# A change to a kernel

A Trainium2 kernel in raw Bass. Each change is traced through the code before it is run; then its result is given, and at the end why.

## The inputs

From the reference program:

~~~python
D_MODEL = 1024
BATCH = 1
SEQ = 1024
DEPTH = 1
DEC_BATCH = 8
DEC_SEQ = 1
PAST_LEN = 8192
PAGE_SIZE = 128
D_MIX = D_MODEL
C_A = D_MIX // 2
C_B = D_MIX - C_A
HEAD_A = 64
H_A = C_A // HEAD_A
LORA_DECAY = 32
LORA_AAA = 32
LORA_GATE = 96
N_SHIFT = 3 * C_A + LORA_DECAY + LORA_AAA + LORA_GATE
N_IN = N_SHIFT + 2 * C_B
SPLIT_A = (C_A, 2 * C_A, 3 * C_A, 3 * C_A + LORA_DECAY, 3 * C_A + LORA_DECAY + LORA_AAA)
CONV_W = 4
LRU_BLOCKS = 8
LRU_BW = C_B // LRU_BLOCKS
LRU_C = 8.0
N_GROUPS = 4
EXP_PER_GROUP = 4
N_EXPERTS = N_GROUPS * EXP_PER_GROUP
TOP_K = 2
D_EXPERT = 256
ALPHA = (2 * DEPTH) ** 0.25
BETA = (8 * DEPTH) ** -0.25
LN_EPS = 1e-5
GN_EPS = 64e-5
kernel_name = "hymba_rwkv7_rglru_hmoe_deepnorm_step"
~~~

The reference program's inputs, by name, type and shape:

~~~text
x_prompt: float32 [1, 1024, 1024]
x_sample: float32 [8, 1, 1024]
c_prompt: float32 [1, 1024]
c_sample: float32 [8, 1024]
state_wkv: float32 [1, 8, 8, 64, 64]
state_shift: float32 [1, 8, 1024]
state_conv: float32 [1, 8, 3, 512]
state_lru: float32 [1, 8, 512]
w_ada: float32 [1, 1024, 6144]
b_ada: float32 [1, 6144]
w_in: float32 [1, 1024, 2720]
mu_shift: float32 [1, 1696]
w0: float32 [1, 512]
w_decay_up: float32 [1, 32, 512]
a0: float32 [1, 512]
w_a_up: float32 [1, 32, 512]
w_g_up: float32 [1, 96, 512]
k_k: float32 [1, 512]
k_a: float32 [1, 512]
r_k: float32 [1, 8, 64]
lnx_gain: float32 [1, 512]
lnx_bias: float32 [1, 512]
conv_w: float32 [1, 4, 512]
conv_b: float32 [1, 512]
w_rgate: float32 [1, 8, 64, 64]
b_rgate: float32 [1, 512]
w_igate: float32 [1, 8, 64, 64]
b_igate: float32 [1, 512]
lru_lambda: float32 [1, 512]
w_out: float32 [1, 1024, 1024]
ln1_gain: float32 [1, 1024]
ln1_bias: float32 [1, 1024]
w_router_group: float32 [1, 1024, 4]
b_router_group: float32 [1, 4]
w_router_expert: float32 [1, 1024, 16]
b_router_expert: float32 [1, 16]
w_exp_gate: float32 [1, 16, 1024, 256]
w_exp_up: float32 [1, 16, 1024, 256]
w_exp_down: float32 [1, 16, 256, 1024]
ln2_gain: float32 [1, 1024]
ln2_bias: float32 [1, 1024]
~~~

## The kernel

This version passes the check below. Parts that the changes do not touch are left out, as marked.

~~~python
from contextlib import ExitStack
import numpy as np
import concourse.bass as bass
from concourse import mybir
ALU = mybir.AluOpType
ACT = mybir.ActivationFunctionType
F32 = mybir.dt.float32
I32 = mybir.dt.int32
U32 = mybir.dt.uint32
AX_X = mybir.AxisListType.X
P = 128
D_MODEL = 1024
KC = D_MODEL // P
SEQ = 1024
DEC = 8
NTOK = SEQ + DEC
NCOL = NTOK + DEC
NJ = 4
HEAD = 64
CHUNK = 64
HALF = 512
GRP = 256
PAD = 3
# ... lines 24 to 30 left out
MOD0 = 8
# ... lines 32 to 44 left out
def build(nc, x_all, c_t, shift_t, wkv0, conv0, lru0, state_conv, w_ada, b_ada, w_in, w_lo, prm, mu_lo,
# ... lines 46 to 52 left out
    with ExitStack() as ctx:
        def sb(name, shape, stack=ctx):
# ... lines 55 to 57 left out
        ps = ctx.enter_context(nc.psum_tensor("ps", [P, 8, 512], F32))
        arena = ctx.enter_context(nc.sbuf_tensor("arena", [P, ARENA], F32))
        at = [0]
        def take(n):
            at[0] += n
            assert at[0] <= ARENA
            return arena[:, at[0] - n:at[0]]
# ... lines 65 to 68 left out
        yT = v3(take(KC * NTOK), KC)
        modT = v3(take(48 * 9), 48)
        ident = take(P)
        blk_ones = take(P)
# ... lines 73 to 78 left out
        before = take(P)
# ... lines 80 to 90 left out
        S = v3(take(2 * P), 2)
# ... lines 92 to 97 left out
        psm = take(3 * NJ * DEC).rearrange("p (q j b) -> p q j b", q=3, j=NJ)
        pgs = v3(take(NJ * DEC), NJ)
        pxs = v3(take(NJ * DEC), NJ)
        base = at[0]
# ... lines 102 to 112 left out
        mod_mm = sem("mod_mm")
        mod_out = sem("mod_out")
# ... lines 115 to 123 left out
        win_out = sem("win_out")
        lora_shifted = sem("lora_shifted")
        lora_tanh = sem("lora_tanh")
        lora_ready = sem("lora_ready")
        outs = sem("outs")
# ... lines 129 to 136 stand in the diff
                   "dt_out", "ak_out", "de_out", "tok_out", "akv_out", "d2_out", "d4_out", "d8_out",
                   "p1_out", "p2_out", "p3_out", "nt_out", "f_out", "z0_out", "f2_out", "z1_out",
# ... lines 139 to 142 left out
        SAMP = {}
# ... lines 144 to 188 left out
        y_ready = sem("y_ready")
        y_stored = [sem(f"y_stored{i}") for i in range(2)]
# ... lines 191 to 197 stand in the diff
        wa_up = take(512)[0:64]
        g_up = take(512)[0:96]
# ... lines 200 to 212 stand in the diff
                o = g * GB
                self.c0 = g * GRP
                self.b = 4 * g
                def take(n):
                    nonlocal o
                    o += n
                    return grpb[:, o - n:o]
# ... lines 220 to 240 left out
                return ps[:, self.b + i, :]
        grp = [Grp(0), Grp(1)]
# ... lines 243 to 250 stand in the diff
        lgt = v3(take(9 * 20), 9)
        rt_a = [v3(take(9 * 4), 9) for _ in range(8)]
        rt_s = [take(9) for _ in range(8)]
        pos1, pos2, pp1, pp2, psn = (take(9) for _ in range(5))
# ... lines 255 to 284 left out
        s_vr, s_sa, s_yr = (take(32) for _ in range(3))
        s_yrow = take(P)[0:32]
# ... lines 287 to 293 stand in the diff
        uu = v3(take(4 * P), 4)
        tcmp = v3(take(STEPS * NEXP), STEPS)
        at[0] = late
        exgu = [v3(arena[:, yT_at + 4096 * b:yT_at + 4096 * (b + 1)], KC) for b in range(2)]
        exdn = [v3(arena[:, 2048 * b:2048 * (b + 1)], 2) for b in range(2)]
        xg = v3(take(2 * D_MODEL), 2)
        xgt = [v3(take(D_MODEL), KC) for _ in range(2)]
# ... lines 301 to 307 left out
        V, A, T, G = nc.vector, nc.scalar, nc.tensor, nc.gpsimd
        HV = {**h, **g_, **samp}
        ROWS2 = (16, 32, 24, 40)
        def pcol(q, j):
            return par[:, q, j:j + 1]
        D_W0, D_A0, D_OKA, D_RG, D_IG, D_ML, D_NML, D_TMP = range(8)
        def dcol(q, j):
            return der[:, q, j:j + 1]
        @block.sync
        def _(sp):
            sp.dma_start(cs, c_t).then_inc(ld_cs, 16)
            for dst, src in ((par, prm), (mu_wa, mu_lo[0:64]), (mu_gd, mu_lo[64:160]), (bada, b_ada),
                             (wa_up, w_wa_up), (g_up, w_g_up)):
                sp.dma_start(dst, src).then_inc(ld_const, 16)
# ... lines 322 to 325 left out
            def load_mod(n):
                if n >= 2:
                    sp.wait_ge(mod_mm, n - 1)
# ... lines 329 to 337 left out
            sp.dma_start(hT[:, :, NTOK:NCOL], shift_t).then_inc(ld_prev, 16)
            for n in range(3):
                sp.dma_start(win[:, n % 3, :], w_in[n]).then_inc(ld_win[n % 3], 16)
# ... lines 341 to 343 left out
            for n in range(3, 5 * NJ):
                sp.wait_ge(win_mm, 3 * (n - 3 + 2) + 3)
                sp.dma_start(win[:, n % 3, :], w_in[n]).then_inc(ld_win[n % 3], 16)
            sp.wait_ge(win_mm, 3 * (5 * NJ + 2))
            sp.wait_ge(outs, 16 * 5)
            for k in range(KC):
                sp.dma_start(wout[:, k, :], w_out[k]).then_inc(ld_wout, 16)
            sp.wait_ge(HV["half_done"], 2 * NJ)
# ... lines 352 to 368 left out
            for i, (r0, rt) in enumerate(TILES):
# ... lines 370 to 372 left out
                if i == 6:
                    sp.wait_ge(outs, 16 * 8)
                    sp.wait_ge(ld_late, 16 * 10)
                    sp.dma_start(rows_s[0:DEC], mod_scr[:, 1:9, :].rearrange("n b c -> b n c")).then_inc(ld_late, 16)
# ... lines 377 to 395 left out
        def _(pool):
            def link(ins):
                chain_p.on(ins)
                pool.wait_ge(chain_p.sem, chain_p.n)
# ... lines 400 to 411 left out
            for n in range(2):
                for dst, src in ((rg, w_rg), (ig, w_ig)):
                    r0 = slice(64 * n, 64 * n + 64)
                    pool.dma_start(dst[r0, :, r0], src[:, r0, :].rearrange("j c d -> c j d")).then_inc(ld_samp, 16)
# ... lines 416 to 440 left out
            link(G.iota(iota_t, [[P, STEPS + 1]], base=0, channel_multiplier=0, allow_small_or_imprecise_dtypes=True))
            link(G.iota(tok_id, [[P, 9]], base=0, channel_multiplier=1, allow_small_or_imprecise_dtypes=True))
            select(valid[:, 8:9], [[1, 1]], ALU.is_ge, DEC - 1, -1)
            select(tok_id[:, 8:9], [[1, 1]], ALU.is_ge, DEC - 1, -1)
            G.tensor_scalar(blk_mean, blk_ones, 1.0 / HEAD, None, ALU.mult).then_inc(consts_ready, 1)
            pool.wait_ge(ht_dve, 9)
            pool.wait_ge(ht_act, 8)
# ... lines 448 to 454 stand in the diff
            pool.dma_start(s_Sf, wkv0).then_inc(ld_samp, 16)
            pool.dma_start(s_conv, conv0).then_inc(ld_samp, 16)
            pool.dma_start(s_lru0, lru0).then_inc(ld_samp, 16)
            pool.dma_start(wkvp_o.rearrange("j p v -> p j v"), sfin).then_inc(outs, 16)
# ... lines 459 to 478 left out
            pool.wait_ge(outs, 16 * 7)
            pool.wait_ge(*SAMP["s_y"])
            pool.dma_start(wkvs_o, s_Sf).then_inc(outs, 16)
# ... lines 482 to 487 left out
            pool.wait_ge(outs, 16 * 8)
            pool.dma_start(lru_o, lru_last).then_inc(outs, 16)
# ... lines 490 to 508 left out
            pool.wait_ge(outs, 16 * 9)
        @block.tensor
        def _(pe):
            bank = [ps[:, i, :] for i in range(8)]
            pe.wait_ge(silu_ready, 1)
            def mod_mms(n, bank_):
                pe.wait_ge(ld_ada[n % 2], 16 * (n // 2 + 1))
                for m in range(2):
                    for k in range(KC):
                        mm = T.matmul(ps[:, bank_, 16 * m:16 * m + 9], ada[n % 2][:, k, P * m:P * m + P],
                                      csg[:, k, :], start=(k == 0), stop=(k == KC - 1))
                mm.then_inc(mod_mm, 1)
# ... lines 521 to 523 left out
            pe.wait_ge(mod_out, MOD0)
# ... lines 525 to 531 left out
                                      xn[i][0:rt, P * k:P * k + P], ident[0:rt, 0:rt])
                tr_.then_inc(xn_turned, 1)
# ... lines 534 to 540 stand in the diff
                    for k in range(KC):
                        mm = T.matmul(ps[0:rows, c, 0:w], lhs(k), hT[:, k, c0:c0 + w],
                                      start=(k == 0), stop=(k == KC - 1))
# ... lines 544 to 552 stand in the diff
            pe.wait_ge(ld_const, 16 * 6)
            pe.wait_ge(ld_samp, 16 * 4)
# ... lines 555 to 585 stand in the diff
                                yield hh, a, slice(HEAD * hh, HEAD * hh + HEAD)
                    def stage(g, name, waits, products):
                        gi = 2 * it + g
                        for w in waits:
                            pe.wait_ge(HV[w], gi + 1)
                        for out, lhs, rhs in products:
                            mm = T.matmul(out, lhs, rhs, start=True, stop=True)
# ... lines 593 to 611 left out
                    for g in range(2):
                        q = grp[g]
                        pe.wait_ge(HV["ak_out"], 2 * it + g + 1)
# ... lines 615 to 667 left out
                    for g in range(2):
# ... lines 669 to 677 left out
                        for n in range(4):
# ... lines 679 to 690 left out
                            t_ = slice(P * a + HEAD * c, P * a + HEAD * c + HEAD)
                            T.matmul(q.bank(1)[:, t_], S[:, n % 2, :], q.rh[:, t_], start=False,
# ... lines 693 to 698 stand in the diff
            pe.wait_ge(HV["half_done"], 2 * NJ)
            for n in range(4):
                mm = T.transpose(bank[0][0:9 * KC, P * n:P * n + P],
                                 modT[:, ROWS2[n]:ROWS2[n] + KC, :].rearrange("p k b -> p (k b)"), ident)
            mm.then_inc(row_mm, 1)
            for b_, lhs, rhs in ((4, wa_up[0:32], pwa[0:32]), (5, wa_up[32:64], pwa[32:64]), (6, g_up, pgd)):
# ... lines 705 to 833 left out
        def _(act):
            def link(ins):
                chain_a.on(ins)
                act.wait_ge(chain_a.sem, chain_a.n)
            act.wait_ge(ld_cs, 16)
            A.activation(csg, cs, ACT.Tanh, scale=0.5).then_inc(cond_tanh, 1)
# ... lines 840 to 843 left out
            A.activation(der[:, D_TMP, :], der[:, D_TMP, :], ACT.Ln, bias=ones[:, 0:1]).then_inc(lam_ln, 1)
            for i, (r0, rt) in enumerate(TILES):
# ... lines 846 to 848 left out
                A.activation(sd[0:rt], mv[0:rt, 1:2], ACT.Sqrt, bias=eps[0:rt, 0:1]).then_inc(sd_ready, 1)
            act.wait_ge(mod_out, MOD0)
            for i, (r0, rt) in enumerate(TILES):
                if i < 8:
                    act.wait_ge(xn_turned, i + 1)
                    for k in range(4, 8):
# ... lines 855 to 871 stand in the diff
            A.activation(pwa[0:32, PAD:PAD + NTOK], pwa[0:32, PAD:PAD + NTOK], ACT.Tanh).then_inc(lora_tanh, 1)
            A.activation(pgd[:, PAD:PAD + NTOK], pgd[:, PAD:PAD + NTOK], ACT.Tanh, scale=0.5).then_inc(lora_tanh, 1)
            act.wait_ge(params_ready, 1)
# ... lines 875 to 910 stand in the diff
                    def two(g, b):
                        return ps[:, 4 * g + b:4 * g + b + 2, :].rearrange("p b x -> p (b x)")
                    for g in range(2):
                        q = grp[g]
                        act.wait_ge(HV["turned"], 2 * it + g + 1)
                        A.activation(q.vb, q.bank(3), ACT.Copy)
                        A.activation(q.kflat, q.bank(2)[:, 256:512], ACT.Copy)
                        A.activation(q.z_flat[:, 0:256], q.bank(2)[:, 0:256], ACT.Copy).then_inc(HV["tok_out"], 1)
# ... lines 919 to 931 left out
                    for g in range(2):
                        q = grp[g]
                        act.wait_ge(state_mm, 4 * (2 * it + g + 1))
                        A.activation(Y[:, q.c0:q.c0 + GRP], q.bank(1)[:, 0:GRP], ACT.Copy).then_inc(HV["y_out"], 1)
                    act.wait_ge(HV["centred"], it + 1)
                    A.activation(tmp, Y, ACT.Square).then_inc(HV["ysq_ready"], 1)
                    act.wait_ge(HV["var_mm"], it + 1)
                    A.activation(eP, ps[:, 1, :], ACT.Sqrt, bias=eps[:, 1:2]).then_inc(HV["gsd_ready"], 1)
            def tile_act(dst, src, f, scale, bias):
                for j in range(NJ):
                    s_ = dcol(scale, j) if isinstance(scale, int) else scale
                    last = A.activation(dst[:, j, :], src(j), f, scale=s_, bias=dcol(bias, j))
# ... lines 944 to 949 left out
            A.activation(s_g, ps[:, 6, 0:SN].rearrange("p (j b) -> p j b", j=NJ), ACT.Copy).then_inc(SAMP["s_wa"][0], 1)
# ... lines 951 to 954 left out
            tile_act(s_tr, lambda j: s_tr[:, j, :], ACT.Exp, D_NML, D_NML).then_inc(SAMP["s_lexp"][0], 1)
            act.wait_ge(*SAMP["s_lam"])
            A.activation(s_vecs[:, 1], s_lam, ACT.Exp).then_inc(SAMP["s_w"][0], 1)
            act.wait_ge(*SAMP["s_norm"])
            A.activation(s_t.rearrange("p j b -> p (j b)"), ps[:, 4, 0:SN], ACT.Sqrt).then_inc(SAMP["s_nrm"][0], 1)
            act.wait_ge(*SAMP["s_q"])
            A.activation(s_t2, s_t2, ACT.Sqrt).then_inc(SAMP["s_mult"][0], 1)
            A.activation(s_mu, pgs, ACT.Gelu_apprx_tanh).then_inc(SAMP["s_gelu"][0], 1)
            def h2t_copy(i):
# ... lines 964 to 967 left out
                for n in range(2):
                    last = A.activation(h2t[:, 4 * n:4 * n + 4, 0:rt],
                                        ps[:, 4 + n, :].rearrange("p (k t) -> p k t", k=4)[:, :, 0:rt], ACT.Copy)
                last.then_inc(h2t_out, 1)
            for i, (r0, rt) in enumerate(TILES):
                if i == 6:
                    act.wait_ge(*SAMP["s_cent"])
                    A.activation(s_t, s_y, ACT.Square).then_inc(SAMP["s_sqr"][0], 1)
                if i == 8:
                    h2t_copy(7)
                    act.wait_ge(*SAMP["s_var"])
                    A.activation(s_t1.rearrange("p j b -> p (j b)"), ps[:, 7, 0:SN], ACT.Sqrt,
                                 bias=eps[:, 1:2]).then_inc(SAMP["s_gsd"][0], 1)
                act.wait_ge(var_ready, 9 + 2 * i + 1)
                A.activation(sd[0:rt], mv[0:rt, 1:2], ACT.Sqrt, bias=eps[0:rt, 0:1]).then_inc(sd_ready, 1)
                act.wait_ge(var_ready, 9 + 2 * i + 2)
                A.activation(sd[0:rt], mv[0:rt, 1:2], ACT.Sqrt, bias=eps[0:rt, 0:1]).then_inc(sd_ready, 1)
# ... lines 985 to 988 left out
            A.activation(rt_a[0], rt_a[0], ACT.Exp).then_inc(ex_ready, 1)
            act.wait_ge(lg2_ready, 1)
            A.activation(rt_s[3], rt_s[3], ACT.Exp).then_inc(ex2_ready, 1)
            act.wait_ge(route_ready, 1)
            def rows_copy(s, b):
                act.wait_ge(xg_turned, s + 1)
                A.activation(xgt[b].rearrange("p k t -> p (k t)"), ps[:, 0:2, :].rearrange("p b x -> p (b x)"),
                             ACT.Copy).then_inc(xgt_out, 1)
# ... lines 997 to 999 left out
            def hidden_copy(s, b):
                act.wait_ge(hid_turned, s + 1)
                A.activation(hidt[b].rearrange("p c t -> p (c t)"), ps[:, 4 + b, 0:DEXP], ACT.Copy).then_inc(hidt_out, 1)
# ... lines 1003 to 1023 left out
            for i, (r0, rt) in enumerate(TILES):
                act.wait_ge(var_ready, 27 + i + 1)
                A.activation(sd[0:rt], mv[0:rt, 1:2], ACT.Sqrt, bias=eps[0:rt, 0:1]).then_inc(sd_ready, 1)
# ... lines 1027 to 1031 left out
        def _(dve):
            def link(ins):
                chain_v.on(ins)
                dve.wait_ge(chain_v.sem, chain_v.n)
            def done(ins, s_, n):
                ins.then_inc(s_, 1)
                dve.wait_ge(s_, n)
            TT, TS, STT = V.tensor_tensor, V.tensor_scalar, V.scalar_tensor_tensor
# ... lines 1040 to 1058 left out
            def mod_rows(n):
                dve.wait_ge(mod_mm, n + 1)
                src = ps[:, n, 0:32].rearrange("p (m b) -> p m b", m=2)[:, :, 0:9]
                TT(modT[:, 2 * n:2 * n + 2, :], src, bada[:, 2 * n:2 * n + 2].unsqueeze(2).to_broadcast([P, 2, 9]),
                   ALU.add).then_inc(mod_out, 1)
            def ht_tile(i):
                r0, rt = TILES[i]
                dve.wait_ge(xn_turned, i + 1)
                if i < 8:
                    for k in range(4):
                        last = TS(hT[:, k, r0:r0 + rt], ps[:, 2 * (i % 4), P * k:P * k + P],
                                  modT[:, 8 + k, 0:1], modT[:, k, 0:1], ALU.mult, ALU.add)
                else:
                    for b_ in range(2):
                        src = ps[:, 2 * (i % 4) + b_, :].rearrange("p (k t) -> p k t", k=4)[:, :, 0:DEC]
                        dst = hT[:, 4 * b_:4 * b_ + 4, SEQ:NTOK]
                        link(TT(dst, src, modT[:, 8 + 4 * b_:12 + 4 * b_, 1:9], ALU.mult))
                        last = TT(dst, dst, modT[:, 4 * b_:4 * b_ + 4, 1:9], ALU.add)
                last.then_inc(ht_dve, 1)
# ... lines 1078 to 1086 left out
            dve.wait_ge(mod_out, MOD0)
# ... lines 1088 to 1093 left out
            S0, S1 = PAD + SEQ, PAD + NTOK
            dve.wait_ge(win_out, 6)
            for b_, mu, rows in ((pwa, mu_wa, 64), (pgd, mu_gd, 96)):
                link(shift(b_, PAD + HALF, HALF, mu, rows))
                link(shift(b_, PAD, HALF, mu, rows))
                link(TT(tmp[0:rows, 0:DEC], b_[:, S1:S1 + DEC], b_[:, S0:S1], ALU.subtract))
                link(STT(out=b_[:, S0:S1], in0=tmp[0:rows, 0:DEC], scalar=mu, in1=b_[:, S0:S1], op0=ALU.mult,
                         op1=ALU.add))
            V.memset(rs, 0.0).then_inc(lora_shifted, 1)
# ... lines 1103 to 1167 stand in the diff
                        return m.unsqueeze(1).to_broadcast([P, 4, P])
                    def v4(ap):
                        return ap.rearrange("p h a t -> p (h a) t")
                    for g in range(2):
                        q = grp[g]
                        gi = 2 * it + g + 1
# ... lines 1174 to 1210 left out
                    for g in range(2):
# ... lines 1212 to 1217 left out
                        for n in range(4):
                            t_ = q.tt[:, n % 2, n // 2, :]
                            end = q.c0 + CHUNK * n + CHUNK - 1
                            last = STT(out=t_, in0=ident, scalar=eP[:, end:end + 1], in1=t_, op0=ALU.mult, op1=ALU.add)
                        done(last, HV["tt_out"], gi)
                    for g in range(2):
                        q = grp[g]
                        for n in range(4):
                            cur = 4 * (2 * it + g) + n + 1
                            dve.wait_ge(state_mm, cur)
                            done(TT(S[:, (n + 1) % 2, :], q.bank(2 + n % 2)[:, 256:384], blk_ones, ALU.mult),
                                 state_out, cur)
                    dve.wait_ge(HV["mean_mm"], n1)
                    done(TT(Y, Y, ps[:, 0, :], ALU.subtract), HV["centred"], n1)
                    dve.wait_ge(HV["gsd_ready"], n1)
                    link(V.reciprocal(eP, eP))
# ... lines 1234 to 1243 stand in the diff
            V.tensor_copy(mod_rows_sb, ps[0:9 * KC, 0, :]).then_inc(row_out, 1)
            dve.wait_ge(ld_samp, 16 * 7)
            link(TT(s_xc, s_conv[:, :, 0, :], pb(CW0), ALU.mult))
            for m in (1, 2, 3):
                link(TT(s_kk, s_conv[:, :, m, :] if m < 3 else pxs, pb(CW0 + m), ALU.mult))
                link(TT(s_xc, s_xc, s_kk, ALU.add))
            done(TT(s_xc, s_xc, pb(C_BIAS), ALU.add), *SAMP["s_conv"])
# ... lines 1251 to 1316 left out
            dve.wait_ge(outs, 16 * 7)
# ... lines 1318 to 1422 left out
            for n in range(18):
# ... lines 1424 to 1426 left out
                TS(uu[:, n % 4, :], iota_p, pp[:, n % 9:n % 9 + 1], None, ALU.is_equal).then_inc(hot_ready, 1)
# ... lines 1428 to 1466 left out
def kernel(x_prompt, x_sample, c_prompt, c_sample, state_wkv, state_shift, state_conv, state_lru,
# ... lines 1468 to 1475 left out
    def rows(w):
# ... lines 1477 to 1483 left out
    at = {"k": ca, "r": 0, "v": 2 * ca, "rec": sh + ca, "gate": sh}
    mu = np.asarray(mu_shift)[0]
    st = np.asarray(state_wkv)[0].reshape(DEC, NJ, 2, HEAD, HEAD)
    d = {
        "x_all": x,
        "c_t": c.reshape(9, KC, P).transpose(2, 1, 0),
        "shift_t": np.asarray(state_shift)[0].reshape(DEC, KC, P).transpose(2, 1, 0),
        "wkv0": st.transpose(1, 0, 2, 3, 4).reshape(P, 2048),
        "conv0": np.asarray(state_conv)[0].reshape(DEC, 3, NJ, P).transpose(3, 2, 1, 0),
        "lru0": np.asarray(state_lru)[0].reshape(DEC, NJ, P).transpose(2, 1, 0),
        "state_conv": np.asarray(state_conv)[0],
# ... lines 1495 to 1501 stand in the diff
            lnx_gain[0], lnx_bias[0], conv_w[0][0], conv_w[0][1], conv_w[0][2], conv_w[0][3], conv_b[0],
            b_rgate[0], b_igate[0], lru_lambda[0])], 1),
        "mu_lo": mu[3 * ca:].reshape(160, 1),
# ... lines 1505 to 1516 left out
    outs = {"y_all": (NTOK, D_MODEL), "wkvp_o": (NJ, P, P), "wkvs_o": (P, 2048), "shift_o": (P, KC, 9),
# ... lines 1518 to 1524 left out
    for name, shape in outs.items():
# ... lines 1526 to 1540 left out
~~~

## The check

Each version is built for the chip and then run in the instruction-level simulator with its race detector on. The run must end, and the outputs must be finite and agree with the reference within bounds. A version can fail by a data race, a semaphore race, a deadlock, NaN or inf, wrong values, a read of memory that it has not written, or a refusal by the build. The simulator fills memory that was never written with NaN and refuses most reads of bytes that still belong to an earlier tile.

## Change 1, to the kernel above

~~~diff
--- before.py
+++ after.py
@@ -129,8 +129,8 @@
         def names(*ns):
             return {n: sem(n) for n in ns}
         h = names("up_mm", "gate_mm", "norm_mm", "bonus_mm", "mean_mm", "var_mm",
-                  "ta_ready", "g_ready", "sq_ready", "nrm_ready", "exp_ready", "gates_tanh",
-                  "lru_exp", "lru_mult", "gelu_ready", "conv_ready", "cum_ready", "q_ready",
+                  "ta_ready", "sq_ready", "nrm_ready", "exp_ready", "gates_tanh",
+                  "lru_exp", "lru_mult", "conv_ready", "cum_ready", "q_ready",
                   "rkp_ready", "prep_done", "shifted", "bonus_out", "centred", "ysq_ready", "gsd_ready", "half_done")
         g_ = names("gram_b", "gram_k", "gram_l", "turned", "akv_mm", "d2_mm", "p2_mm", "p3_mm", "p4_mm",
                    "f_mm", "z1_mm", "z2_mm", "rt_mm",
@@ -191,7 +191,7 @@
         chain_v = Signal(ctx, nc, "chain_v")
         chain_a = Signal(ctx, nc, "chain_a")
         chain_p = Signal(ctx, nc, "chain_p")
-        pk, pr, pv, prec, pgate = (take(PAD + NCOL) for _ in range(5))
+        pk, pr, pv, prec = (take(PAD + NCOL) for _ in range(4))
         pwa = take(PAD + NCOL)[0:64]
         pgd = take(PAD + NCOL)[0:96]
         win = v3(take(3 * KC * P), 3)
@@ -200,13 +200,18 @@
         rg = v3(take(NJ * P), NJ)
         ig = v3(take(NJ * P), NJ)
         reset = take(HALF)
-        work = take(16 * HALF)
-        (tmp, lam, cum, eP, eN, aa, kk, k2, bb, AR0, AR1, Bh, Kh, rkp, gg, Y) = (
-            work[:, i * HALF:(i + 1) * HALF] for i in range(16))
-        AR = work[:, 9 * HALF:11 * HALF].rearrange("p (w t) -> p w t", w=2)
+        work = take(18 * HALF)
+        tmp, Y = work[:, 0:HALF], work[:, HALF:2 * HALF]
+        kept, ARs = [], []
+        for n in range(2):
+            o = (2 + 8 * n) * HALF
+            kept.append([work[:, o + i * HALF:o + (i + 1) * HALF] for i in range(8)])
+            ARs.append(work[:, o:o + 2 * HALF].rearrange("p (w t) -> p w t", w=2))
         GB = 5888
         grpb = take(2 * GB)
-        xc, tr, ti, t2, hs = (grpb[:, i * HALF:(i + 1) * HALF] for i in range(5))
+        gbuf = [grpb[:, i * HALF:(i + 1) * HALF] for i in range(22)]
+        lru_bufs = [gbuf[5 * n:5 * n + 5] for n in range(2)]
+        prep_bufs = [gbuf[10 + 6 * n:16 + 6 * n] for n in range(2)]
         wlo = grpb[:, 4096:4096 + KC * 160].rearrange("p (k m) -> p k m", k=KC)
         class Grp:
             def __init__(self, g):
@@ -243,8 +248,8 @@
         ada = [grpb[:, 2048 * i:2048 * (i + 1)].rearrange("p (k m) -> p k m", k=KC) for i in range(2)]
         xn = ([work[:, D_MODEL * i:D_MODEL * (i + 1)] for i in range(5)] +
               [grpb[:, GB + D_MODEL * i:GB + D_MODEL * (i + 1)] for i in range(4)])
-        cs = work[:, 5 * D_MODEL:5 * D_MODEL + 72].rearrange("p (k b) -> p k b", k=KC)
-        csg = work[:, 5 * D_MODEL + 72:5 * D_MODEL + 144].rearrange("p (k b) -> p k b", k=KC)
+        cs = grpb[:, 22 * HALF:22 * HALF + 72].rearrange("p (k b) -> p k b", k=KC)
+        csg = grpb[:, 22 * HALF + 72:22 * HALF + 144].rearrange("p (k b) -> p k b", k=KC)
         at[0] = base
         x1 = v3(take(9 * D_MODEL), 9)
         rowb = v3(take(4 * D_MODEL), 4)
@@ -287,7 +292,6 @@
         s_conv = take(3 * SN).rearrange("p (j r b) -> p j r b", j=NJ, r=3)
         s_lru0 = take(SN).rearrange("p (j b) -> p j b", j=NJ)
         mod_rows_sb = take(4 * P)[0:9 * KC]
-        assert at[0] <= base + 32845
         at[0] = late
         ge = take(9 * (STEPS + 1)).rearrange("p (i s) -> p i s", i=9)
         wt = take(2 * 9 * STEPS).rearrange("p (a i s) -> p a i s", a=2, i=9)
@@ -448,7 +452,7 @@
             pool.dma_start(shift_o, hT[:, :, SEQ - 1:NTOK]).then_inc(outs, 16)
             pool.dma_start(convs_o, state_conv[:, 1:3, :]).then_inc(outs, 16)
             for j in range(NJ):
-                pool.wait_ge(win_out, 6 + 15 * j + 12)
+                pool.wait_ge(win_out, 6 + 15 * j + 9)
                 pool.dma_start(conv_o[j], prec[:, PAD + SEQ - 3:PAD + NTOK]).then_inc(outs, 16)
             pool.wait_ge(HV["half_done"], 2 * NJ)
             pool.wait_ge(HV["y_out"], 16)
@@ -534,7 +538,7 @@
             pe.wait_ge(ht_dve, 9)
             pe.wait_ge(ht_act, 8)
             pe.wait_ge(ld_prev, 16)
-            def project(n, lhs, rows):
+            def project(n, lhs, rows, beside=None):
                 for c, (c0, w) in enumerate(COLS):
                     if n:
                         pe.wait_ge(win_out, 3 * (n - 1) + c + 1)
@@ -544,9 +548,10 @@
                     mm.then_inc(win_mm, 1)
                     m = MOD0 + 3 * n + c
                     if m < 24:
-                        if m >= MOD0 + 2:
-                            pe.wait_ge(mod_out, m - 1)
-                        mod_mms(m, 3 + m % 2)
+                        pe.wait_ge(mod_out, m)
+                        mod_mms(m, 7)
+                    if beside:
+                        beside(c)
             pe.wait_ge(ld_lo, 16)
             project(0, lambda k: wlo[:, k, 0:64], 64)
             project(1, lambda k: wlo[:, k, 64:160], 96)
@@ -555,31 +560,52 @@
             for j in range(NJ):
                 if j:
                     pe.wait_ge(HV["half_done"], 2 * j)
-                for q in range(5):
+                js = slice(P * j, P * j + P)
+                def project_tile(q, beside=None):
                     n = 5 * j + q
                     pe.wait_ge(ld_win[n % 3], 16 * (n // 3 + 1))
-                    project(n + 2, lambda k: win[:, n % 3, P * k:P * k + P], P)
+                    project(n + 2, lambda k: win[:, n % 3, P * k:P * k + P], P, beside)
+                def norms(c):
+                    if c == 1:
+                        for hf in range(2):
+                            pe.wait_ge(HV["ta_ready"], 2 * j + hf + 1)
+                            pe.wait_ge(HV["sq_ready"], 2 * j + hf + 1)
+                            T.matmul(bank[3 + 2 * hf], blk_ones, prep_bufs[hf][0], start=True,
+                                     stop=True).then_inc(HV["norm_mm"], 1)
+                def bonuses(c):
+                    if c == 1:
+                        for hf in range(2):
+                            pe.wait_ge(HV["gates_tanh"], 2 * j + hf + 1)
+                            pe.wait_ge(HV["rkp_ready"], 2 * j + hf + 1)
+                            T.matmul(bank[3 + 2 * hf], blk_ones, kept[hf][7], start=True,
+                                     stop=True).then_inc(HV["bonus_mm"], 1)
+                project_tile(0)
+                if j == 0:
+                    pe.wait_ge(lora_ready, 1)
+                for hf in range(2):
+                    t0 = PAD + hf * HALF
+                    T.matmul(bank[3 + 2 * hf], wa_up[0:32, js], pwa[0:32, t0:t0 + HALF], start=True, stop=True)
+                    T.matmul(bank[4 + 2 * hf], wa_up[32:64, js], pwa[32:64, t0:t0 + HALF], start=True,
+                             stop=True).then_inc(HV["up_mm"], 1)
+                project_tile(1, norms)
+                project_tile(2)
+                project_tile(3)
+                for hf in range(2):
+                    xc = lru_bufs[hf][0]
+                    pe.wait_ge(HV["conv_ready"], 2 * j + hf + 1)
+                    pe.wait_ge(HV["nrm_ready"], 2 * j + hf + 1)
+                    T.matmul(bank[3 + 2 * hf], rg[:, j, :], xc, start=True, stop=True)
+                    T.matmul(bank[4 + 2 * hf], ig[:, j, :], xc, start=True, stop=True).then_inc(HV["gate_mm"], 1)
+                project_tile(4, bonuses)
+                pe.wait_ge(HV["prep_done"], j + 1)
+                pe.wait_ge(win_out, 3 * (5 * j + 7))
                 for hf in range(2):
                     it = 2 * j + hf
                     t0 = PAD + hf * HALF
-                    js = slice(P * j, P * j + P)
-                    if it == 0:
-                        pe.wait_ge(lora_ready, 1)
-                    if it:
+                    AR0, AR1, bb, k2, Bh, Kh, eP, rkp = kept[hf]
+                    AR = ARs[hf]
+                    if hf:
                         pe.wait_ge(HV["half_done"], it)
-                    pe.wait_ge(win_out, 3 * (5 * j + 7))
-                    T.matmul(bank[3], wa_up[0:32, js], pwa[0:32, t0:t0 + HALF], start=True, stop=True)
-                    T.matmul(bank[4], wa_up[32:64, js], pwa[32:64, t0:t0 + HALF], start=True, stop=True)
-                    T.matmul(bank[5], g_up[:, js], pgd[:, t0:t0 + HALF], start=True, stop=True).then_inc(HV["up_mm"], 1)
-                    pe.wait_ge(HV["sq_ready"], it + 1)
-                    T.matmul(bank[6], blk_ones, tmp, start=True, stop=True).then_inc(HV["norm_mm"], 1)
-                    pe.wait_ge(HV["conv_ready"], it + 1)
-                    T.matmul(bank[0], rg[:, j, :], xc, start=True, stop=True)
-                    T.matmul(bank[1], ig[:, j, :], xc, start=True, stop=True).then_inc(HV["gate_mm"], 1)
-                    pe.wait_ge(HV["rkp_ready"], it + 1)
-                    T.matmul(bank[7], blk_ones, rkp, start=True, stop=True).then_inc(HV["bonus_mm"], 1)
-                    pe.wait_ge(HV["prep_done"], it + 1)
-                    pe.wait_ge(HV["bonus_out"], it + 1)
                     def heads():
                         for hh in range(2):
                             for a in range(2):
@@ -693,6 +719,7 @@
                                      stop=(n == 3), skip_group_check=True)
                             T.matmul(out, q.tt[:, c, a, :], S[:, n % 2, :], start=False, stop=True).then_inc(state_mm, 1)
                     pe.wait_ge(HV["y_out"], 2 * it + 2)
+                    T.matmul(bank[2], g_up[:, js], pgd[:, t0:t0 + HALF], start=True, stop=True)
                     T.matmul(bank[0], blk_mean, Y, start=True, stop=True).then_inc(HV["mean_mm"], 1)
                     pe.wait_ge(HV["ysq_ready"], it + 1)
                     T.matmul(bank[1], blk_mean, tmp, start=True, stop=True).then_inc(HV["var_mm"], 1)
@@ -855,17 +882,25 @@
                         last = A.activation(hT[:, k, r0:r0 + rt], ps[:, 1 + 2 * (i % 4), P * (k - 4):P * (k - 3)],
                                             ACT.Identity, bias=modT[:, k, 0:1], scale=modT[:, 8 + k, 0:1])
                     last.then_inc(ht_act, 1)
-            def project_out(n, dst):
+            def project_out(n, dst, beside=None, gate=None):
                 for c, (c0, w) in enumerate(COLS):
                     act.wait_ge(win_mm, 3 * n + c + 1)
-                    A.activation(dst[:, PAD + c0:PAD + c0 + w], ps[0:dst.shape[0], c, 0:w], ACT.Copy).then_inc(win_out, 1)
+                    if gate is None:
+                        A.activation(dst[:, PAD + c0:PAD + c0 + w], ps[0:dst.shape[0], c, 0:w], ACT.Copy).then_inc(win_out, 1)
+                    else:
+                        if c == 2:
+                            A.activation(pgs[:, gate, :], ps[:, c, SEQ - c0:NTOK - c0], ACT.Copy)
+                        w = min(w, SEQ - c0)
+                        A.activation(yT[:, NJ + gate, c0:c0 + w], ps[:, c, 0:w], ACT.Gelu_apprx_tanh).then_inc(win_out, 1)
                     m = MOD0 + 3 * n + c
                     if m < 24:
                         act.wait_ge(mod_mm, m + 1)
                         for a in range(2):
-                            last = A.activation(modT[:, 2 * m + a, :], ps[:, 3 + m % 2, 16 * a:16 * a + 9],
+                            last = A.activation(modT[:, 2 * m + a, :], ps[:, 7, 16 * a:16 * a + 9],
                                                 ACT.Identity, bias=bada[:, 2 * m + a:2 * m + a + 1])
                         last.then_inc(mod_out, 1)
+                    if beside:
+                        beside(c)
             project_out(0, pwa)
             project_out(1, pgd)
             act.wait_ge(lora_shifted, 1)
@@ -875,36 +910,48 @@
             for j in range(NJ):
                 if j:
                     act.wait_ge(HV["half_done"], 2 * j)
-                for q, dst in enumerate((pk, pr, pv, prec, pgate)):
-                    if q == 3 and j:
-                        act.wait_ge(outs, 16 * (2 + j))
-                    project_out(2 + 5 * j + q, dst)
+                def decays_norms(c):
+                    if c == 1:
+                        for hf in range(2):
+                            sq, lam, cum, eN, aa, kk = prep_bufs[hf]
+                            act.wait_ge(HV["cum_ready"], 2 * j + hf + 1)
+                            A.activation(kept[hf][6], cum, ACT.Exp)
+                            A.activation(lam, lam, ACT.Exp)
+                            A.activation(eN, cum, ACT.Exp, scale=-1.0).then_inc(HV["exp_ready"], 1)
+                        for hf in range(2):
+                            act.wait_ge(HV["norm_mm"], 2 * j + hf + 1)
+                            A.activation(prep_bufs[hf][5], ps[:, 3 + 2 * hf, :], ACT.Sqrt).then_inc(HV["nrm_ready"], 1)
+                project_out(2 + 5 * j, pk)
+                for hf in range(2):
+                    sq, lam, cum, eN, aa, kk = prep_bufs[hf]
+                    act.wait_ge(HV["up_mm"], 2 * j + hf + 1)
+                    A.activation(lam, ps[:, 3 + 2 * hf, :], ACT.Tanh, scale=0.5, bias=dcol(D_W0, j))
+                    A.activation(aa, ps[:, 4 + 2 * hf, :], ACT.Tanh, scale=0.5, bias=dcol(D_A0, j)).then_inc(HV["ta_ready"], 1)
+                act.wait_ge(HV["shifted"], j + 1)
+                for hf in range(2):
+                    o = PAD + hf * HALF
+                    A.activation(prep_bufs[hf][0], pk[:, o:o + HALF], ACT.Square,
+                                 scale=pcol(K_K, j)).then_inc(HV["sq_ready"], 1)
+                project_out(3 + 5 * j, pr, decays_norms)
+                if j:
+                    act.wait_ge(outs, 16 * (2 + j))
+                project_out(4 + 5 * j, prec)
+                project_out(5 + 5 * j, pv)
+                for hf in range(2):
+                    xc, tr, ti, t2, hs = lru_bufs[hf]
+                    act.wait_ge(HV["gate_mm"], 2 * j + hf + 1)
+                    link(A.activation(tr, ps[:, 3 + 2 * hf, :], ACT.Tanh, scale=0.5, bias=dcol(D_RG, j)))
+                    A.activation(ti, ps[:, 4 + 2 * hf, :], ACT.Tanh, scale=0.5, bias=dcol(D_IG, j)).then_inc(HV["gates_tanh"], 1)
+                    link(A.activation(t2, tr, ACT.Tanh, scale=dcol(D_ML, j), bias=dcol(D_ML, j)))
+                    A.activation(tr, tr, ACT.Exp, scale=dcol(D_NML, j), bias=dcol(D_NML, j)).then_inc(HV["lru_exp"], 1)
+                project_out(6 + 5 * j, None, gate=j)
+                for hf in range(2):
+                    act.wait_ge(HV["q_ready"], 2 * j + hf + 1)
+                    t2 = lru_bufs[hf][3]
+                    A.activation(t2, t2, ACT.Sqrt).then_inc(HV["lru_mult"], 1)
                 for hf in range(2):
                     it = 2 * j + hf
-                    o = PAD + hf * HALF
-                    cols = slice(o, o + HALF)
-                    if it:
-                        act.wait_ge(HV["half_done"], it)
-                    act.wait_ge(HV["up_mm"], it + 1)
-                    A.activation(lam, ps[:, 3, :], ACT.Tanh, scale=0.5, bias=dcol(D_W0, j))
-                    A.activation(aa, ps[:, 4, :], ACT.Tanh, scale=0.5, bias=dcol(D_A0, j)).then_inc(HV["ta_ready"], 1)
-                    A.activation(gg, ps[:, 5, :], ACT.Copy).then_inc(HV["g_ready"], 1)
-                    act.wait_ge(HV["shifted"], j + 1)
-                    A.activation(tmp, pk[:, cols], ACT.Square, scale=pcol(K_K, j)).then_inc(HV["sq_ready"], 1)
-                    act.wait_ge(HV["norm_mm"], it + 1)
-                    A.activation(kk, ps[:, 6, :], ACT.Sqrt).then_inc(HV["nrm_ready"], 1)
-                    act.wait_ge(HV["gate_mm"], it + 1)
-                    link(A.activation(tr, ps[:, 0, :], ACT.Tanh, scale=0.5, bias=dcol(D_RG, j)))
-                    A.activation(ti, ps[:, 1, :], ACT.Tanh, scale=0.5, bias=dcol(D_IG, j)).then_inc(HV["gates_tanh"], 1)
-                    link(A.activation(t2, tr, ACT.Tanh, scale=dcol(D_ML, j), bias=dcol(D_ML, j)))
-                    A.activation(tr, tr, ACT.Exp, scale=dcol(D_NML, j), bias=dcol(D_NML, j)).then_inc(HV["lru_exp"], 1)
-                    act.wait_ge(HV["cum_ready"], it + 1)
-                    A.activation(eP, cum, ACT.Exp)
-                    A.activation(lam, lam, ACT.Exp)
-                    A.activation(eN, cum, ACT.Exp, scale=-1.0).then_inc(HV["exp_ready"], 1)
-                    act.wait_ge(HV["q_ready"], it + 1)
-                    A.activation(t2, t2, ACT.Sqrt).then_inc(HV["lru_mult"], 1)
-                    A.activation(pgate[:, cols], pgate[:, cols], ACT.Gelu_apprx_tanh).then_inc(HV["gelu_ready"], 1)
+                    eP = kept[hf][6]
                     def out(g, name, wait, dst, src):
                         act.wait_ge(HV[wait], 2 * it + g + 1)
                         A.activation(dst, src, ACT.Copy).then_inc(HV[name], 1)
@@ -1103,65 +1150,102 @@
             dve.wait_ge(lora_tanh, 2)
             done(TS(pgd[:, PAD:S1], pgd[:, PAD:S1], 0.5, 0.5, ALU.mult, ALU.add), lora_ready, 1)
             for j in range(NJ):
-                dve.wait_ge(win_out, 6 + 15 * j + 9)
-                for q, (b_, mu) in enumerate(((pk, MU_K), (pr, MU_R), (pv, MU_V))):
+                def shift_tile(q, b_, mu):
                     link(shift(b_, PAD + HALF, HALF, pcol(mu, j)))
                     link(shift(b_, PAD, HALF, pcol(mu, j)))
                     link(TT(tmp[:, 0:DEC], b_[:, S1:S1 + DEC], b_[:, S0:S1], ALU.subtract))
-                    link(STT(out=psm[:, q, j, :], in0=tmp[:, 0:DEC], scalar=pcol(mu, j), in1=b_[:, S0:S1],
-                             op0=ALU.mult, op1=ALU.add))
-                dve.wait_ge(win_out, 6 + 15 * j + 15)
-                link(V.tensor_copy(pxs[:, j, :], prec[:, S0:S1]))
-                done(V.tensor_copy(pgs[:, j, :], pgate[:, S0:S1]), HV["shifted"], j + 1)
+                    return STT(out=psm[:, q, j, :], in0=tmp[:, 0:DEC], scalar=pcol(mu, j), in1=b_[:, S0:S1],
+                               op0=ALU.mult, op1=ALU.add)
+                def chunks(ap):
+                    return ap.rearrange("p (c t) -> p c t", t=CHUNK)
+                def ends(eP):
+                    return chunks(eP)[:, :, CHUNK - 1:CHUNK].to_broadcast([P, HALF // CHUNK, CHUNK])
+                dve.wait_ge(win_out, 6 + 15 * j + 3)
+                done(shift_tile(0, pk, MU_K), HV["shifted"], j + 1)
                 V.memset(S[:, 0, :], 0.0).then_inc(s_zero, 1)
                 for hf in range(2):
-                    it = 2 * j + hf
-                    n1 = it + 1
-                    o = PAD + hf * HALF
-                    cols = slice(o, o + HALF)
-                    link(TS(xc, prec[:, o - 3:o - 3 + HALF], pcol(CW0, j), pcol(C_BIAS, j), ALU.mult, ALU.add))
-                    for m in (1, 2):
-                        link(STT(out=xc, in0=prec[:, o - 3 + m:o - 3 + m + HALF], scalar=pcol(CW0 + m, j), in1=xc,
-                                 op0=ALU.mult, op1=ALU.add))
-                    done(STT(out=xc, in0=prec[:, cols], scalar=pcol(CW3, j), in1=xc, op0=ALU.mult, op1=ALU.add),
-                         HV["conv_ready"], n1)
+                    n1 = 2 * j + hf + 1
+                    sq, lam, cum, eN, aa, kk = prep_bufs[hf]
                     dve.wait_ge(HV["ta_ready"], n1)
                     link(TS(lam, lam, -0.5 * DECAY, -0.5 * DECAY, ALU.mult, ALU.add))
                     link(TS(aa, aa, 0.5, 0.5, ALU.mult, ALU.add))
                     link(V.tensor_tensor_scan(cum, reset, lam, 0.0, ALU.mult, ALU.add))
                     done(TT(lam, cum, lam, ALU.subtract), HV["cum_ready"], n1)
+                for hf in range(2):
+                    n1 = 2 * j + hf + 1
+                    o = PAD + hf * HALF
+                    cols = slice(o, o + HALF)
+                    sq, lam, cum, eN, aa, kk = prep_bufs[hf]
+                    AR0, AR1, bb, k2, Bh, Kh, eP, rkp = kept[hf]
                     dve.wait_ge(HV["nrm_ready"], n1)
                     link(TS(kk, kk, 1e-12, None, ALU.max))
                     link(V.reciprocal(kk, kk))
                     link(STT(out=kk, in0=pk[:, cols], scalar=pcol(K_K, j), in1=kk, op0=ALU.mult, op1=ALU.mult))
-                    link(TS(tmp, aa, pcol(K_A, j), dcol(D_OKA, j), ALU.mult, ALU.add))
-                    link(TT(k2, pk[:, cols], tmp, ALU.mult))
-                    done(STT(out=rkp, in0=pr[:, cols], scalar=pcol(R_K, j), in1=k2, op0=ALU.mult, op1=ALU.mult),
-                         HV["rkp_ready"], n1)
+                    link(TS(sq, aa, pcol(K_A, j), dcol(D_OKA, j), ALU.mult, ALU.add))
+                    link(TT(k2, pk[:, cols], sq, ALU.mult))
                     link(TT(bb, kk, aa, ALU.mult))
                     dve.wait_ge(HV["exp_ready"], n1)
                     link(STT(out=AR0, in0=kk, scalar=-1.0, in1=lam, op0=ALU.mult, op1=ALU.mult))
+                    link(TT(bb, bb, eN, ALU.mult))
+                    link(TT(chunks(Bh), chunks(bb), ends(eP), ALU.mult))
+                dve.wait_ge(win_out, 6 + 15 * j + 6)
+                link(shift_tile(1, pr, MU_R))
+                for hf in range(2):
+                    n1 = 2 * j + hf + 1
+                    o = PAD + hf * HALF
+                    cols = slice(o, o + HALF)
+                    AR0, AR1, bb, k2, Bh, Kh, eP, rkp = kept[hf]
+                    done(STT(out=rkp, in0=pr[:, cols], scalar=pcol(R_K, j), in1=k2, op0=ALU.mult, op1=ALU.mult),
+                         HV["rkp_ready"], n1)
                     link(TT(AR1, pr[:, cols], eP, ALU.mult))
-                    link(TT(bb, bb, eN, ALU.mult))
-                    link(TT(k2, k2, eN, ALU.mult))
-                    ends = eP.rearrange("p (c t) -> p c t", t=CHUNK)[:, :, CHUNK - 1:CHUNK].to_broadcast([P, HALF // CHUNK, CHUNK])
-                    link(TT(Bh.rearrange("p (c t) -> p c t", t=CHUNK), bb.rearrange("p (c t) -> p c t", t=CHUNK), ends, ALU.mult))
-                    done(TT(Kh.rearrange("p (c t) -> p c t", t=CHUNK), k2.rearrange("p (c t) -> p c t", t=CHUNK), ends, ALU.mult),
-                         HV["prep_done"], n1)
-                    dve.wait_ge(HV["bonus_mm"], n1)
-                    done(TT(rkp, ps[:, 7, :], pv[:, cols], ALU.mult), HV["bonus_out"], n1)
+                    link(TT(k2, k2, prep_bufs[hf][3], ALU.mult))
+                    link(TT(chunks(Kh), chunks(k2), ends(eP), ALU.mult))
+                dve.wait_ge(win_out, 6 + 15 * j + 9)
+                if j == 0:
+                    dve.wait_ge(mod_mm, 24)
+                for hf in range(2):
+                    o = PAD + hf * HALF
+                    xc = lru_bufs[hf][0]
+                    link(TS(xc, prec[:, o - 3:o - 3 + HALF], pcol(CW0, j), pcol(C_BIAS, j), ALU.mult, ALU.add))
+                    for m in (1, 2):
+                        link(STT(out=xc, in0=prec[:, o - 3 + m:o - 3 + m + HALF], scalar=pcol(CW0 + m, j), in1=xc,
+                                 op0=ALU.mult, op1=ALU.add))
+                    done(STT(out=xc, in0=prec[:, o:o + HALF], scalar=pcol(CW3, j), in1=xc, op0=ALU.mult, op1=ALU.add),
+                         HV["conv_ready"], 2 * j + hf + 1)
+                link(V.tensor_copy(pxs[:, j, :], prec[:, S0:S1]))
+                dve.wait_ge(win_out, 6 + 15 * j + 12)
+                link(shift_tile(2, pv, MU_V))
+                for hf in range(2):
+                    n1 = 2 * j + hf + 1
+                    xc, tr, ti, t2, hs = lru_bufs[hf]
                     dve.wait_ge(HV["lru_exp"], n1)
                     link(TS(ti, ti, 0.5, 0.5, ALU.mult, ALU.add))
                     link(TT(ti, ti, xc, ALU.mult))
                     link(TS(hs, t2, 1.0, None, ALU.add))
                     link(V.reciprocal(hs, hs))
                     done(STT(out=t2, in0=t2, scalar=2.0, in1=hs, op0=ALU.mult, op1=ALU.mult), HV["q_ready"], n1)
+                for hf in range(2):
+                    n1 = 2 * j + hf + 1
+                    o = PAD + hf * HALF
+                    dve.wait_ge(HV["bonus_mm"], n1)
+                    done(TT(kept[hf][7], ps[:, 3 + 2 * hf, :], pv[:, o:o + HALF], ALU.mult), HV["bonus_out"], n1)
+                for hf in range(2):
+                    n1 = 2 * j + hf + 1
+                    xc, tr, ti, t2, hs = lru_bufs[hf]
                     dve.wait_ge(HV["lru_mult"], n1)
                     link(TT(ti, ti, t2, ALU.mult))
                     link(V.tensor_tensor_scan(hs, tr, ti, lru_last[:, j, 0:1] if hf else 0.0, ALU.mult, ALU.add))
                     link(V.tensor_copy(lru_last[:, j, 0:1], hs[:, HALF - 1:HALF]))
-                    dve.wait_ge(HV["gelu_ready"], n1)
-                    link(TT(yT[:, NJ + j, HALF * hf:HALF * hf + HALF], hs, pgate[:, cols], ALU.mult))
+                    dve.wait_ge(win_out, 6 + 15 * j + 15)
+                    y_ = yT[:, NJ + j, HALF * hf:HALF * hf + HALF]
+                    last = TT(y_, hs, y_, ALU.mult)
+                    if hf == 0:
+                        link(last)
+                done(last, HV["prep_done"], j + 1)
+                for hf in range(2):
+                    it = 2 * j + hf
+                    n1 = it + 1
+                    AR0, AR1, bb, k2, Bh, Kh, eP, rkp = kept[hf]
                     def banks2(g, b_, w):
                         return ps[:, 4 * g + b_:4 * g + b_ + 2, 0:w]
                     def four(m):
@@ -1234,10 +1318,9 @@
                     link(TT(Y, Y, eP, ALU.mult))
                     link(TS(Y, Y, pcol(LNX_G, j), pcol(LNX_B, j), ALU.mult, ALU.add))
                     link(TT(Y, Y, rkp, ALU.add))
-                    dve.wait_ge(HV["g_ready"], n1)
                     if hf:
                         link(V.tensor_copy(sfin[:, j, :], S[:, 0, :]))
-                    done(TT(yT[:, j, HALF * hf:HALF * hf + HALF], Y, gg, ALU.mult), HV["half_done"], n1)
+                    done(TT(yT[:, j, HALF * hf:HALF * hf + HALF], Y, ps[:, 2, :], ALU.mult), HV["half_done"], n1)
             def pb(q):
                 return par[:, q, :].unsqueeze(2).to_broadcast([P, NJ, DEC])
             dve.wait_ge(row_mm, 1)
@@ -1495,7 +1578,7 @@
         "w_ada": np.asarray(w_ada)[0].reshape(KC, P, 24, 256).transpose(2, 1, 0, 3).reshape(24, P, 2048),
         "b_ada": tiles(b_ada[0]),
         "w_in": np.stack([rows(wi[:, at[q] + P * j:at[q] + P * j + P]).reshape(P, KC * P)
-                          for j in range(NJ) for q in ("k", "r", "v", "rec", "gate")]),
+                          for j in range(NJ) for q in ("k", "r", "rec", "v", "gate")]),
         "w_lo": rows(wi[:, 3 * ca:sh]).reshape(P, KC * 160),
         "prm": np.stack([tiles(v) for v in (
             mu[0:ca], mu[ca:2 * ca], mu[2 * ca:3 * ca], w0[0], a0[0], k_k[0], k_a[0], np.asarray(r_k)[0].reshape(-1),
~~~

### Trace

1. Hunks in order.
- Semaphores `g_ready` and `gelu_ready` go. `pgate` goes.
- `work` grows from 16 to 18 HALF, holding `tmp`, `Y` and two `kept` sets. `lru_bufs` are gbuf 0-9 and `prep_bufs` gbuf 10-21, both in `grpb`.
- `cs`/`csg` move to `grpb` 11264-11408. One address assert goes.
- `conv_o` waits for +9 instead of +12.
- PE: `project` gets `beside`, and mod products go to bank 7. Up, norm, gate and bonus products use banks 3-6, per half, between or inside projections. The gate-LoRA product moves to bank 2 near the end.
- ACT: gate projection goes through Gelu into `yT` and by Copy into `pgs`; preparation interleaves with projections.
- DVE: preparation of both halves precedes the chunk phase, closing with one `prep_done` per j.
- Host `w_in` order becomes k, r, rec, v, gate.

2. Space. `pgate` gave back PAD+NCOL = 3+1040 = 1043 columns and `work` takes 1024 more, so the total falls by 19 columns. `base` and the sample buffers keep their sizes. `take` still asserts ARENA.

3. Overlaps at start-up, j = 0. `ada` covers `grpb` 0-4096, `wlo` 4096-5376, four `xn` 5888-9984, `csg` 11264-11408.
- `lru_bufs` cover 0-5120. Could `xc` overwrite weights PE still reads? `dve.wait_ge(mod_mm, 24)` precedes the first `xc` write, and ACT's `tr`, `ti`, `t2` follow `gate_mm`, which follows `conv_ready`. Closed.
- `prep_bufs[0][0]` is 5120-5632 and meets the tail of `wlo`. ACT writes it after `project_out(2)`, whose win_mm wait is past projections 0 and 1, the only `wlo` readers.
- `prep_bufs` end at 22*512 = 11264, exactly where `cs` starts, so `csg` survives until product 23.
- `xn` was transposed before any projection.

4. Mod products. m = 8+3n+c < 24 runs n = 0..4 fully and n = 5 at c = 0. m = 8 waits `mod_out` 8, already met; m = 9 waits 9, which ACT gives after product 8. One bank suffices because each product waits for the previous evacuation. Bank 7's transpose reader was ACT, covered by `ht_act` 8. Nothing in banks 3-6 shares it during the preparation.

5. Could the interleaving deadlock? j = 0, PE order: tile 0, up products, tile 1 with norms after c = 1, tiles 2 and 3, gates, tile 4 with bonuses, `prep_done`.
- Norms need `ta_ready` and `sq_ready` 2; ACT gives both before `project_out(3)`. `sq_ready` needs `shifted` 1, which needs win_out 9, all of projection 2.
- ACT at c = 1 of projection 3 first increments win_out and mod_out 19, then waits `cum_ready` 2 (DVE needs only `ta_ready`) and `norm_mm` 2. PE's c = 2 is not held by these.
- DVE stops at `mod_mm` 24 before conv. Product 23 sits in PE's projection 5 (pv), before the gate wait on `conv_ready`; ACT evacuates prec and pv without DVE.
- Bonuses wait `gates_tanh` 2, issued before `project_out(6)`, and `rkp_ready`, issued before conv. DVE's `q_ready` for both halves precedes its `bonus_mm` wait; ACT's wait for `q_ready` follows the last gate tile.
- `prep_done` then needs `lru_mult` 2 and win_out 6+15 = 21, both reachable. For j = 3, win_out 66 = 3*22 matches 22 projections. No cycle.
- The mod-load interleaving on SP is left out; the order of mod products against projections on PE did not change.

6. PSUM reuse, banks 3-6. Up writes 3, 4, 5, 6. Norms write 3 and 5 after `ta_ready`. Gates write 3-6 after `nrm_ready` (norms read) and `ta_ready`, already waited for. Bonuses write 3 and 5 after `gates_tanh`, which follows both reads. DVE reads bonuses before `prep_done`, and PE's chunk phase waits for that plus win_out. The dropped `bonus_out` wait is thereby covered.

7. Bank 2 at the end. Is `T.matmul(bank[2], g_up...)` too early? Its last reader in the printed lines is DVE's state update for group 0, n = 2. DVE reads the states in order and group 1's `y_out` needs `state_mm` 4*(2it+2), so the recurrence has passed through that read. DVE's final read of `ps[:, 2, :]` follows `mean_mm`, attached to the next matmul; the Trainium skill's TensorE page says matmuls complete in program order. Next tile writes bank 2 after `half_done`.

8. Kept data. `kept[1]` is work 10*512 to 18*512; `tmp` and `Y` are 0-1024, so the first half's chunk phase does not touch the second's. `AR0, AR1` are the first two HALF blocks and match `ARs`. `eP` is index 6, `rkp` 7, `kk` prep index 5, `eN` prep index 3: every numeric use agrees. `grpb` group buffers get written only after `prep_done`, when `lam`, `eN`, `hs` are consumed. For j = 1, ACT and PE wait `half_done` 2 before refilling.

9. ACT's removed `half_done` wait for the second half: its first access waits `turned` 2it+1, and PE issues that after its own `half_done` wait. The order survives.

10. Gate path. `yT[:, NJ+j]` is written by Gelu in three pieces, and DVE multiplies in place after +15. `pgs` takes columns SEQ-c0 to NTOK-c0 of the third piece. The value of COLS is left out; the expression `min(w, SEQ - c0)` needs a third piece starting before SEQ. That cannot be settled here.
ACT copies `pgs` before the Gelu carrying win_out, and its later sample read is behind many waits.

11. Order of tiles. Host k, r, rec, v, gate agrees with ACT pk, pr, prec, pv, gate. Rec done is +9, agreeing with `conv_o` and conv; pr +6, pv +12. Prec overwrite at j waits outs 16*(2+j): two plus j stores, as before. At j = 3 that is 80, so shift_o has landed before SP refills on outs 80.

12. DVE hazards. `sq` is reused after `nrm_ready`, so PE has read it. `rkp` is overwritten after `bonus_mm`. The final y products are linked for half 0 and signalled for half 1. Each DVE product has at most one PSUM input.

13. Weighing: no printed line yields a race, cycle or stale read. The riskiest access is `xc` over `ada`, closed by `dve.wait_ge(mod_mm, 24)`; the remaining doubt is the hidden COLS and left-out uses of renamed buffers. A pass is forecast.

Verdict before the run: it passes the check (chance of passing: 77 in 100).

### Result

The version passed the check.

## Why change 1 passed

A near version failed with a data race:

~~~text
RaceCondition: Single-core race (core 0)
WRITE(arena) without proper synchronization with prior op READ(arena) which is PE instruction #511, but this WRITE is only synchronized with PE instructions through #470.
Prior Instruction I-1284 :  PE Matmult out=[dt.float32@ps_set+3600:[[4096, 128], [1, 9]]] in=[dt.float32@arena_set+36861:[[53000, 128], [1, 9]], dt.float32@arena_set+41013:[[53000, 128], [1, 128]]] start_tensor_calc=True stop_tensor_calc=False tile_size=(128, 128) tile_position=(0, 0) 
[cut]
~~~

From that version to this one:

~~~diff
--- before.py
+++ after.py
@@ -249,6 +249,6 @@
         xn = ([work[:, D_MODEL * i:D_MODEL * (i + 1)] for i in range(5)] +
               [grpb[:, GB + D_MODEL * i:GB + D_MODEL * (i + 1)] for i in range(4)])
-        cs = work[:, 5 * D_MODEL:5 * D_MODEL + 72].rearrange("p (k b) -> p k b", k=KC)
-        csg = work[:, 5 * D_MODEL + 72:5 * D_MODEL + 144].rearrange("p (k b) -> p k b", k=KC)
+        cs = grpb[:, 22 * HALF:22 * HALF + 72].rearrange("p (k b) -> p k b", k=KC)
+        csg = grpb[:, 22 * HALF + 72:22 * HALF + 144].rearrange("p (k b) -> p k b", k=KC)
         at[0] = base
         x1 = v3(take(9 * D_MODEL), 9)
~~~

The weak point is `csg`, the operand of every modulation product. PE reads it through product 23, which runs in projection 5, as it did before the change. The change makes `work` 18 HALF blocks and puts the second half's `AR0` at columns 5120 to 5632. It also lets DVE write `AR0` after `nrm_ready` and `exp_ready`, before `dve.wait_ge(mod_mm, 24)`. The new line `csg = grpb[:, 22 * HALF + 72:22 * HALF + 144]` starts at 11336, past the end of `prep_bufs` at 11264.

The near version kept `csg` at `work` 5192 to 5264, inside that `AR0`. In its message the two PE inputs, 41013 and 36861, lie 4152 apart. That is 9216 + 128 - 5192: `ada[0]` with m = 1 against `csg` with k = 0. The output, 3600 = 7*512 + 16, is in bank 7. The write is likely DVE's `AR0` of half 1, and the reader likely product 20, the first even product after the norms; the part of the message printed here does not name the writer.

Before the change those columns held `AR1`, and DVE first waited `win_out, 6 + 15 * j + 15`, past all the products.

The rule comes from the message: a write needs synchronisation with the earlier read. The passing run is in the simulator only; a chip run is not run.

The trace in hindsight. The forecast was right. Step 3 decided it: `prep_bufs` "end at 22*512 = 11264, exactly where `cs` starts", so `csg` outlives product 23. The trace did not name the old overlap with the second half's `AR0`, and step 13 gave `xc` over `ada` as the riskiest access instead.

The range 11264-11408 that step 3 gives for `csg` is `cs` and `csg` together. Step 10 left `COLS` open because its definition is not printed, step 5 left the SP load order, and step 7's claim that the recurrence has passed the bank 2 read leans on PE lines left out. The pass settles these for the simulator.

To carry over. When a change moves buffer writes earlier or re-cuts a shared work area, recompute the columns of every start-up operand still being read, and find the wait between its last read and the first new write over it.
